# A change to a kernel

A Trainium2 kernel in raw Bass. Each change is traced through the code before it is run; then its result is given, and at the end why.

## The inputs

From the reference program:

~~~python
D_MODEL = 1024
BATCH = 1
SEQ = 128
DEPTH = 2
DEC_BATCH = 1
DEC_SEQ = 256
PAST_LEN = 128
GRID_W = 64
D_CONV = 512
CONV_K = 31
N_HEADS = 8
QK_NOPE = 64
QK_ROPE = 32
QK_DIM = QK_NOPE + QK_ROPE
V_DIM = 64
Q_LORA = 256
KV_LORA = 128
N_GROUPS = 4
EXPERTS_PER_GROUP = 4
N_EXPERTS = N_GROUPS * EXPERTS_PER_GROUP
TOP_K_IN_GROUP = 2
D_EXPERT = 256
ROPE_BASE = 10000.0
Q_BLOCK = 128
EPS = 1e-6
IN_W = 2 * D_CONV + Q_LORA + KV_LORA + QK_ROPE + 2 * D_MODEL
kernel_name = 'hybrid_conv_mla_hmoe_diffusion_step'
~~~

The reference program's inputs, by name, type and shape:

~~~text
x_prompt: float32 [1, 128, 1024]
x_sample: float32 [1, 256, 1024]
cache_ckv: float32 [1, 2, 128, 128]
cache_krope: float32 [1, 2, 128, 32]
c: float32 [1, 1024]
c_ctx: float32 [1024]
w_ada: float32 [2, 1024, 6144]
b_ada: float32 [2, 6144]
norm1: float32 [2, 1024]
w_in: float32 [2, 1024, 3488]
q_lora_norm: float32 [2, 256]
w_uq: float32 [2, 256, 768]
kv_lora_norm: float32 [2, 128]
w_ukv: float32 [2, 128, 1024]
q_norm: float32 [2, 96]
k_norm: float32 [2, 96]
w_o: float32 [2, 512, 1024]
conv_dw: float32 [2, 31, 512]
conv_dw_b: float32 [2, 512]
conv_ln_g: float32 [2, 512]
conv_ln_b: float32 [2, 512]
w_pw2: float32 [2, 512, 1024]
w_out: float32 [2, 1024, 1024]
norm2: float32 [2, 1024]
w_group: float32 [2, 1024, 4]
b_group: float32 [2, 4]
w_expert: float32 [2, 1024, 16]
b_expert: float32 [2, 16]
w1: float32 [2, 16, 1024, 256]
w3: float32 [2, 16, 1024, 256]
w2: float32 [2, 16, 256, 1024]
~~~

## The kernel

This version passes the check below. Parts that the changes do not touch are left out, as marked.

~~~python
from contextlib import ExitStack
import numpy as np
import concourse.bass as bass
from concourse import mybir
F32 = mybir.dt.float32
I32 = mybir.dt.int32
F32R = mybir.dt.float32r
ALU = mybir.AluOpType
ACT = mybir.ActivationFunctionType
AX_X = mybir.AxisListType.X
P = 128
LAYERS = 2
# ... lines 13 to 51 left out
def pre_stream(l):
    ada = iter([("ada", n) for n in range(ADA_FIRST, ADA_UNITS)])
    if l == 0:
        out = []
        for b in range(FIRST_STEPS):
            out += [("first", b), ("first", FIRST_STEPS + b)]
# ... lines 58 to 63 left out
    else:
        out = [next(ada) for _ in range(ADA_AHEAD)] + [("lat", 0), ("lat", 1), next(ada)]
        for c in range(KC):
            out += [("glu", c), next(ada)]
        out += [("uq", 0), ("ukv", 0)]
    for c in range(KD):
        out += [("gate", c)] + [next(ada) for _ in range(GATE_ADAS[l][c])]
    nxt = iter(range(ADA_FIRST))
    for name in ("wo", "pw2"):
        for c in range(2):
            out += [(name, c), ("next", next(nxt))]
    for c in range(4):
        out.append(("wout", c))
        out += [("next", next(nxt)) for _ in range(NEXT_WOUT[c])]
    assert not list(nxt)
    return out
PRE = [[e for e in pre_stream(l) if l < LAYERS - 1 or e[0] != "next"] for l in range(LAYERS)]
PRE_AT = [{e: n for n, e in enumerate(units)} for units in PRE]
PRE_UNITS = [len(units) for units in PRE]
PRE_BASE = [sum(PRE_UNITS[:l]) for l in range(LAYERS + 1)]
PAIR = 2
PAIRS = GROUPS // PAIR
PAIR_EXPERTS = PAIR * EPG
PAIR_UNITS = 3 * PAIR_EXPERTS
SPLIT = [e for e in PRE[0] if e[0] in ("lat", "glu", "gate", "wo", "pw2", "wout")]
SPLIT_AT = {e: n for n, e in enumerate(SPLIT)}
PRE_SPLITS = len(SPLIT)
EARLY_SPLITS = SPLIT_AT[("wo", 0)]
MOE_PLACES = 4
def place_of(n):
    if SPLIT_AT[("gate", 0)] <= n < EARLY_SPLITS:
        return (n - SPLIT_AT[("gate", 0)]) % 2
    return (n - EARLY_SPLITS + 2) % 3 if n >= EARLY_SPLITS else n % 3
def pair_stream():
    out = [("up", 0, 0), ("up", 0, 1)]
    for e in range(PAIR_EXPERTS - 1):
        out += [("up", e + 1, 0), ("up", e + 1, 1), ("down", e, 0)]
    return out + [("down", PAIR_EXPERTS - 1, 0)]
STREAM = pair_stream()
STREAM_AT = {e: n for n, e in enumerate(STREAM)}
_FIELDS = [("b_ada", 48), ("norm1", KD), ("norm2", KD), ("dw", KC * TAPS), ("dw_b", KC), ("ln_g", KC),
           ("ln_b", KC), ("q_lora", QL // P), ("kv_lora", 1), ("q_norm", QK), ("k_norm", QK),
           ("route_b", GROUPS + EXPERTS), ("route_w", KD * (GROUPS + EXPERTS)),
           ("cache_ckv", PAST), ("cache_kr", ROPE)]
FIELD = {}
NPAR = 0
for _n, _w in _FIELDS:
    FIELD[_n] = (NPAR, NPAR + _w)
    NPAR += _w
NR = GROUPS + EXPERTS
C_ID, C_ONE, C_TRI, C_SLOT, C_FOLD, C_ROPE, C_ORD, C_ADA = 0, 128, 256, 384, 512, 544, 544 + 64, 544 + 68
NCONST = C_ADA + 16
CONV_DIAG = 2 * KD - 3
CONV_PARTS = KD
QUAD = 32
QUADS = P // QUAD
CONV_GLU = [0, 8, 8, 10]
CONV_GATES = [12, 6, 6, 6, 6, 6, 6, 9]
BACK_BANKS = (2, 3, 6, 7, 0, 1, 4, 5)
BACK_EARLY = 3
QUARTERS = 4
def pair_steps(last):
    out = [("split", 3), ("split", 4), ("gate", 0), ("split", 5), ("turn", 0), ("split", 6)]
    for e in range(1, PAIR_EXPERTS - 1):
        out += [("gate", e), ("split", 3 * e + 4)]
        if e == EPG:
            out += [("sum", 0), ("sum", 1)]
        out += [("split", 3 * e + 5), ("turn", e)]
        if e == 2:
            out.append(("places", 0))
        out.append(("split", 3 * e + 6))
    out += [("gate", PAIR_EXPERTS - 1), ("split", PAIR_UNITS + 1), ("turn", PAIR_EXPERTS - 1)]
    out += [("gather", 0), ("gather", 1), ("split", PAIR_UNITS + 2), ("sum", 2), ("sum", 3), ("gather", 2),
            ("gather", 3), ("weights", 0)]
    return [(kind, n) for kind, n in out
            if not last or kind not in ("gather", "weights") and not (kind == "split" and n >= PAIR_UNITS)]
def adas_after(l, kind, c):
    n = PRE_AT[l][(kind, c)] + 1
    out = []
    while n < PRE_UNITS[l] and PRE[l][n][0] in ("ada", "next"):
        out.append(PRE[l][n])
        n += 1
# ... lines 146 to 151 stand in the diff
WEIGH_LAG = 6
STEPS = SCORES + WEIGH_LAG
PROBS = 7
TURNED = 4
SCORE_BANKS = (0, 1, 2)
TURN_BANKS = (3, 4, ADA_BANK)
WO_AHEAD = {SCORES: 0, SCORES + 2: 1, SCORES + 4: 2, STEPS - 1: 3}
def score_of(i):
    p, t, a = i // (2 * TT), i % (2 * TT) // 2, i % 2
    return 2 * p + a, t
def attention_steps():
    out = []
    for i in range(STEPS):
        if i < SCORES:
            out.append(("scores", i))
        if 0 <= i - TURN_LAG < SCORES:
            out.append(("turn", i - TURN_LAG))
        n = i - WEIGH_LAG
        if n >= 0 and n % 2:
            out.append(("weigh", n // 2))
        if i in WO_AHEAD:
            out.append(("wo", WO_AHEAD[i]))
    return out
def pre_jobs():
    jobs = []
    def add(name, index, taker, bank=None):
        if bank is None:
            bank = add.next
            add.next = (add.next + 1) % add.banks
        jobs.append((name, index, bank, taker))
    add.next, add.banks = 0, ADA_BANK
    add("ss", 0, "act")
    for t in range(TT):
        add("lat", t, "dve", 4 + t)
    for c in range(KC):
        add("glu_a", c, "dve")
        add("glu_b", c, "act")
        if c == LATT_AFTER:
            for n in range(3):
                add("latT", n, "dve")
    for j in range(QUADS):
        add("cpart", j, "act")
    for j in range(2 * TT):
        add("q", j, "act")
    for t in range(KT):
        add("k", t, "act")
        add("v", t, "act")
    add("csum", 0, "act")
    for c in range(KD):
        add("gate", 2 * c, "act")
        add("gate", 2 * c + 1, "act")
    add("mean", 0, "dve")
    for h in range(H):
        add("qT", h, "act")
    add("var", 0, "act")
    for h in range(H):
        add("kT", h, "act")
    for kind, n in attention_steps():
        if kind == "scores":
            add("s", n, "act", SCORE_BANKS[n % 3])
        elif kind == "turn":
            add("pT", n, "act" if n % 2 else "dve", TURN_BANKS[n % 3])
        elif kind == "weigh" and n % TT == TT - 1:
            add("oT", n // TT, "dve", 5 + n // TT % 2)
    add.next, add.banks = 0, ADA_BANK
    for c in range(KD):
        add("wo", c, "dve")
    add("srow", 0, "act")
    for c in range(KD):
        add("pw2", c, "dve")
    for c in range(KD):
        add("wout", c, "dve", c % 2)
        if 1 <= c <= HROW_EARLY:
            add("hrow", c - 1, "dve", 5 + (c - 1) % 2)
    add("lrow", 0, "act", 2)
    add("ss", 1, "act", 3)
    add("lg", 0, "dve", 4)
    for c in range(HROW_EARLY, KD):
        add("hrow", c, "dve", 5 + c % 2 if c < KD - 1 else 0)
    add("rank", 0, "dve", 3)
    return jobs
JOBS = pre_jobs()
JOB = {(n, i): k for k, (n, i, _, _) in enumerate(JOBS)}
FULL_JOBS = [j for j in JOBS if j[0] != "o"]
FULL = {(n, i): k for k, (n, i, _, _) in enumerate(FULL_JOBS)}
TAKEN = {}
for _who in ("act", "dve"):
    for _k, (_n, _i, _, _) in enumerate([j for j in JOBS if j[3] == _who]):
# ... lines 240 to 244 left out
def build(nc, wpre, wmoe, x0, cond, par_in, const_in, x_out, ckv_out, kr_out):
    ctx = ExitStack()
    with ctx:
        def sem(name):
            return ctx.enter_context(nc.semaphore(name))
# ... lines 250 to 268 left out
        const = place("const", NCONST)
# ... lines 270 to 289 left out
        rounds, before = counts[0:1, 0:LAYERS], counts[0:1, LAYERS:2 * LAYERS + 1]
# ... lines 291 to 409 left out
        ps = ctx.enter_context(nc.psum_tensor("ps", [P, 8, 512], F32))
        ident = const[:, C_ID:C_ID + P]
        ones = const[:, C_ONE:C_ONE + P]
        tri = const[:, C_TRI:C_TRI + P]
        slot_no = const[:, C_SLOT:C_SLOT + P]
        fold = const[:, C_FOLD:C_FOLD + QUAD]
        rope = const[:, C_ROPE:C_ROPE + 64].rearrange("p (t s a f) -> p t s a f", t=2, s=2, a=2)
        order4 = const[:, C_ORD:C_ORD + 4]
# ... lines 418 to 429 left out
        raw_used = sem("raw_used")
# ... lines 431 to 501 left out
        x_moe = sem("x_moe")
# ... lines 503 to 536 left out
        def ps_of(name, index=0):
            return ps[:, JOBS[JOB[(name, index)]][2], :]
# ... lines 539 to 557 left out
        def _(sp):
            sp.dma_start(cond_sb[:, :, :], cond).then_inc(loaded, 16)
            sp.dma_start(const[:, :], const_in).then_inc(loaded, 16)
# ... lines 561 to 575 left out
                    elif l > 0:
                        sp.wait_ge(split_lo, base + (n - SLOTS + 2))
                    sp.dma_start(slot(pre_slot(l, n)), wpre[PRE_BASE[l] + n]).then_inc(w_landed[pre_slot(l, n)], 16)
                def experts(i, pair, layers_first=False):
                    split_base = splits_before(sp, l, i)
                    for m in range(PAIR_UNITS):
                        at = moe_slot(l, m)
                        if layers_first and m < SLOTS:
                            wait_read(PRE_UNITS[l] - SLOTS + m)
                        else:
                            sp.wait_ge(split_lo, split_base + (PRE_SPLITS + m - SLOTS + 2))
                        sp.dma_start(slot(at), wmoe[l, pair, m]).then_inc(w_landed[at], 16)
                experts(done, 0, layers_first=True)
                for pair in range(1, PAIRS):
                    experts(done + pair, pair)
                sp.wait_ge(routed, l + 1)
                n = passes(sp, l)
                with sp.If(n > 1):
                    with sp.Fori(1, n) as p:
                        with sp.Fori(0, PAIRS) as pair:
                            experts(done + p * PAIRS + pair, pair)
                with sp.Else():
                    pass
            total = rounds_before(sp, LAYERS)
            for c in range(0, KD, 2):
                sp.wait_ge(x_moe, total * KD + (c + 2))
                sp.dma_start(x_out[:, c:c + 2, :], x[:, c:c + 2, :]).then_inc(x_stored, 16)
            sp.wait_ge(x_stored, 16 * KD // 2)
            sp.wait_ge(ckv_stored, 32 * LAYERS)
        @block.gpsimd
        def _(pool):
            pool.dma_start(par, par_in[0]).then_inc(par_loaded, 16)
            for l in range(LAYERS):
                pool.wait_ge(squares_added, l + 1)
                settle(pool)
                nc.gpsimd.memset(u[:, :, :], 0.0).then_inc(u_cleared, 1)
                pool.wait_ge(par_loaded, l * 16 + 16)
                pool.wait_ge(loaded, 32)
                nc.gpsimd.tensor_tensor(conv_diag, fold.unsqueeze(1).broadcast_to([P, TAPS, QUAD]),
                                        dw[:, 0, :].unsqueeze(2).broadcast_to([P, TAPS, QUAD]), ALU.mult
                                        ).then_inc(taps_spread, 1)
                wait_taken(pool, l, "latT", 2)
                pool.dma_start(ckv_out[l], ckvT[:, 0:CTX]).then_inc(ckv_stored, 16)
                pool.dma_start(kr_out[l], kr[:, 0, :]).then_inc(ckv_stored, 16)
                for i in range(SCORES):
                    n = CTX if score_of(i)[1] == 0 else LAT + PAST
                    pool.wait_ge(sums_inverted, l * SCORES + (i + 1))
                    nc.gpsimd.tensor_scalar(probs[i % PROBS][:, 0:n], probs[i % PROBS][:, 0:n], row_sum[:, i:i + 1], None,
                                            ALU.mult).then_inc(probs_scaled, 1)
                if l < LAYERS - 1:
                    pool.wait_ge(routed, l + 1)
                    pool.dma_start(par, par_in[l + 1]).then_inc(par_loaded, 16)
        @block.tensor
        def _(pe):
            mm = nc.tensor.matmul
            held = []
            def first(ins):
                if held:
                    ins.then_inc(held.pop(0), 1)
                return ins
            def transposes(out, srcs):
                for n, src in enumerate(srcs):
                    m = nc.tensor.transpose(out[:, n * P:(n + 1) * P], src, ident)
                    if n == 0 and len(srcs) > 1:
                        first(m)
                return m
            def product(out, lhs, rhs):
                n = len(lhs)
                for i in range(n):
                    m = mm(out, lhs[i], rhs[i], start=(i == 0), stop=(i == n - 1))
                    if i == 0 and n > 1:
                        first(m)
                return m
            def split_product(out, lhs, rhs, start=True, stop=True, await_chunk=None):
                n = len(lhs)
                for i, ((lh, ll), (rh, rl)) in enumerate(zip(lhs, rhs)):
                    if await_chunk is not None:
                        await_chunk(i)
                    for j, (a, b) in enumerate(((lh, rh), (lh, rl), (ll, rh))):
                        m = mm(out, a, b, start=(start and i == 0 and j == 0), stop=(stop and i == n - 1 and j == 2))
# ... lines 656 to 661 stand in the diff
                for c in range(2):
                    for j in range(4):
                        m = mm(ps[32 * j:32 * j + 32, ADA_BANK, 0:ADA_COLS], condp[:, 2 * j + c, at:at + 32], w[:, 2 * j + c, :],
                               start=(u == 0 and c == 0), stop=(u == units - 1 and c == 1))
                        if c == 0 and j == 0:
                            first(m)
                return m
            def ada_columns(batches):
                pe.wait_ge(ada_taken, batches)
                for c in range(2):
                    m = mm(ps[:, ADA_BANK, c * 32:(c + 1) * 32], ada_rows[:, c * P:(c + 1) * P], fold, start=True, stop=True)
                    if c == 0:
                        first(m)
                m.then_inc(adaT_full, 1)
            pe.wait_ge(loaded, 32)
            pe.wait_ge(condp_ready, 1)
            for l in range(LAYERS):
                done = rounds_before(pe, l)
                base = splits_before(pe, l, done)
                base16 = landed16(pe, done)
                def begin(name, index=0, source=None):
                    j = JOB[(name, index)]
                    bank = JOBS[j][2]
                    earlier = [(n, i) for n, i, b, _ in JOBS[:j] if b == bank][-1:] + ([source] if source else [])
                    last = {TAKEN[e][0]: e for e in sorted(earlier, key=lambda e: TAKEN[e][1])}
                    for e in last.values():
                        wait_taken(pe, l, *e)
                    return ps[:, bank, :]
                def raw_unit(kind, c):
                    at = PRE_AT[l][(kind, c)]
                    pe.wait_ge(w_landed[pre_slot(l, at)], base16 + turns_in(l, at))
                    return slot(pre_slot(l, at))
                def split_unit(kind, c, chunks, width=None):
                    n = SPLIT_AT[(kind, c)]
                    wait_made(pe, base, n)
                    used = chunks * width if width else UNIT
                    hi, lo = (v3(a[place_of(n)][:, 0:used], chunks) for a in (w_hi, w_lo))
                    return lambda a, b: [(hi[:, d, a:b], lo[:, d, a:b]) for d in range(chunks)]
                def pairs(hi, lo, chunks, a, b):
                    return [(hi[:, d, a:b], lo[:, d, a:b]) for d in range(chunks)]
                def first_rows(b, k):
                    if k == 0:
                        pe.wait_ge(adaT_taken, b)
                    m = ada_rows_of(raw_unit("first", k * FIRST_STEPS + b), k, 2)
                    if k == 1:
                        m.then_inc(ada_full, 1)
                    held.append(raw_used)
                def ada(entry):
                    kind, n = entry
                    first_unit, end = ADA_PARTS[kind]
                    w = raw_unit(kind, n)
                    if n == first_unit:
                        pe.wait_ge(adaT_taken, batches_before(l, kind))
                        if kind == "next":
                            wait_taken(pe, l, "pT", max(i for i in range(SCORES) if TURN_BANKS[i % 3] == ADA_BANK))
                        else:
                            pe.wait_ge(x_moe, done * KD + (BACK_BANKS.index(ADA_BANK) + 1))
                    m = ada_rows_of(w, n - first_unit, end - first_unit)
                    if n == end - 1:
                        m.then_inc(ada_full, 1)
                    held.append(raw_used)
                def square_sum():
                    out = begin("ss", 0)
                    pe.wait_ge(squares_added, l + 1)
                    mm(out[:, 0:TOK], ones, rs[:, 0:TOK], start=True, stop=True).then_inc(psum_full, 1)
                def latent(c, outs):
                    w = split_unit("lat", c // 4, 4, LAT_W)(0, LAT_W)
                    pe.wait_ge(h_ready, l * KD + (c + 1))
                    for t in range(TT):
                        m = split_product(outs[t][:, 0:LAT_W], pairs(h_hi, h_lo, KD, t * P, (t + 1) * P)[c:c + 1],
                                          w[c % 4:c % 4 + 1], start=(c == 0), stop=(c == KD - 1))
                        if c == KD - 1:
                            m.then_inc(psum_full, 1)
                    if c % 4 == 3:
                        held.append(split_used)
                if l == 0:
                    first_rows(0, 0)
                    square_sum()
                    first_rows(0, 1)
                    ada_columns(1)
                    outs = [begin("lat", t) for t in range(TT)]
                    for b in range(1, FIRST_STEPS):
                        first_rows(b, 0)
                        first_rows(b, 1)
                        ada_columns(b + 1)
                        latent(2 * b - 2, outs)
                        latent(2 * b - 1, outs)
                    latent(KD - 2, outs)
                    latent(KD - 1, outs)
# ... lines 751 to 758 stand in the diff
                        if c == LAT_ADA:
                            for e in adas_after(l, "lat", 1):
                                ada(e)
                tokens = pairs(h_hi, h_lo, KD, 0, TOK)
                for c in range(KC):
                    w = split_unit("glu", c, KD)
                    for half, name in enumerate(("glu_a", "glu_b")):
                        out = begin(name, c)
                        split_product(out[:, 0:TOK], w(half * P, (half + 1) * P), tokens).then_inc(psum_full, 1)
                    held.append(split_used)
                    for e in adas_after(l, "glu", c):
                        ada(e)
                    if c == LATT_AFTER:
                        for n in range(3):
                            out = begin("latT", n, source=("lat", TT - 1))
                            transposes(out, [cq[:, t, n * P:(n + 1) * P] if n < 2 else ckv[:, t, :] for t in range(TT)]
                                       ).then_inc(psum_full, 1)
                outs = [begin("cpart", j, source=("glu_a", 0)) for j in range(QUADS)]
                pe.wait_ge(taps_spread, l + 1)
                settle(pe)
                for tap in range(TAPS):
                    for j in range(QUADS):
                        rows, cols = slice(QUAD * j, QUAD * (j + 1)), slice(QUAD * (tap % QUADS), QUAD * (tap % QUADS + 1))
                        m = mm(outs[j][cols, 0:Z_W], conv_diag[rows, tap, :], u[rows, 0, tap:tap + Z_W],
                               start=(tap < QUADS), stop=(tap >= TAPS - QUADS))
                        if tap == TAPS - 1:
                            m.then_inc(psum_full, 1)
                w = raw_unit("uq", 0)
                for j in range(2 * TT):
                    t, half = divmod(j, 2)
                    out = begin("q", j, source=("latT", 1))
                    n = H * QK // 2
                    product(out[:, 0:n], [cqT[:, c, t * P:(t + 1) * P] for c in range(2)],
                            [w[:, c * H * QK + half * n:c * H * QK + (half + 1) * n] for c in range(2)]
                            ).then_inc(psum_full, 1)
                held.append(raw_used)
                w = raw_unit("ukv", 0)
                for t in range(KT):
                    for half, name in enumerate(("k", "v")):
                        out = begin(name, t, source=("latT", 2))
                        product(out[:, 0:512], [ckvT[:, t * P:(t + 1) * P]], [w[:, half * 512:(half + 1) * 512]]
                                ).then_inc(psum_full, 1)
                held.append(raw_used)
                out = begin("csum")
                wait_taken(pe, l, "cpart", QUADS - 1)
                for j in range(QUADS):
                    m = mm(out[QUAD * j:QUAD * (j + 1), 0:Z_W], fold, conv_parts[:, j, :], start=True, stop=True)
                m.then_inc(psum_full, 1)
                for c in range(KD):
                    w = split_unit("gate", c, KD)
                    for half in range(2):
                        out = begin("gate", 2 * c + half)
                        split_product(out[:, 0:TOK], w(half * P, (half + 1) * P), tokens).then_inc(psum_full, 1)
                    held.append(split_used)
                    for e in adas_after(l, "gate", c):
                        ada(e)
                out = begin("mean")
                pe.wait_ge(conv_done, l + 1)
                wait_taken(pe, l, "csum")
                product(out[:, 0:Z_W], [ones] * KC, [z[:, c, :] for c in range(KC)]).then_inc(psum_full, 1)
                for n, (name, tiles) in enumerate((("qT", TT), ("kT", KT))):
                    pe.wait_ge(qk_ready, l * 2 + (n + 1))
                    for hd in range(H):
                        out = begin(name, hd)
                        transposes(out[0:QK, :], [q[:, t, hd, :] if n == 0 else k[:, t, hd, :] for t in range(tiles)]
                                   ).then_inc(psum_full, 1)
                    if n == 0:
                        out = begin("var")
                        pe.wait_ge(z_squared, l + 1)
                        product(out[:, 0:Z_W], [ones] * KC, [u[:, c, HALF:HALF + Z_W] for c in range(KC)]
                                ).then_inc(psum_full, 1)
                        ada_columns(batches_before(l, "ada") + 1)
                def scores(i):
                    hd, t = score_of(i)
                    out = begin("s", i, source=("kT", hd))
                    keys = kT[0:QK, hd, 0:CTX] if t == 0 else kT[0:QK, hd, CTX:KEYS]
                    n = CTX if t == 0 else LAT + PAST
                    product(out[:, 0:n], [qT[0:QK, hd, t * P:(t + 1) * P]], [keys]).then_inc(psum_full, 1)
                def turn_probs(i):
                    hd, t = score_of(i)
# ... lines 839 to 842 left out
                    for b in range(1 if t == 0 else KT - 1):
                        m = nc.tensor.transpose(out[:, b * P:(b + 1) * P], probs[i % PROBS][:, b * P:(b + 1) * P], ident)
                    m.then_inc(psum_full, 1)
                def weigh(n):
# ... lines 847 to 851 left out
                    for b in range(blocks):
                        for a in range(2):
                            hd = 2 * p + a
                            m = mm(out[VD * a:VD * (a + 1), t * P:(t + 1) * P], v[:, k0 + b, hd * VD:(hd + 1) * VD],
# ... lines 856 to 873 left out
                    split_product(ps_of("wo", c)[:, 0:TOK], [(hi[:, a:b], lo[:, a:b])], pairs(oT_hi, oT_lo, 4, 0, TOK)[3:],
                                  start=False).then_inc(psum_full, 1)
                held.append(split_used)
                for e in adas_after(l, "wo", 0):
                    ada(e)
                def widen(name, n, rhs, await_first=None):
                    w = split_unit(name, n, len(rhs))
                    for c in range(4):
                        out = begin(name, n * 4 + c)
                        if c == 0 and await_first is not None:
                            await_first()
                        split_product(out[:, 0:TOK], w(c * P, (c + 1) * P), rhs).then_inc(psum_full, 1)
                    held.append(split_used)
                    for e in adas_after(l, name, n):
                        ada(e)
                widen("wo", 1, pairs(oT_hi, oT_lo, 4, 0, TOK))
                out = begin("srow")
                pe.wait_ge(shift_split, l + 1)
                transposes(out, [shift_flat[:, b * P:(b + 1) * P].bitcast(F32) for b in range(2)]).then_inc(psum_full, 1)
                values = pairs(cT_hi, cT_lo, KC, 0, TOK)
                widen("pw2", 0, values, lambda: pe.wait_ge(conv_act, l + 1))
                widen("pw2", 1, values)
                def turn_rows(c):
                    out = begin("hrow", c)
                    pe.wait_ge(xa_ready, l * KD + (c + 1))
                    transposes(out, [xa[:, c, t * P:(t + 1) * P] for t in range(TT)]).then_inc(psum_full, 1)
                def logit_tile(c, a, stop):
                    j = c % QUADS
                    pe.wait_ge(xa_ready, l * KD + (c + 1 if a == 0 else 1))
                    n = FIELD["route_w"][0] + c * NR
                    return mm(ps_of("lrow")[QUAD * j:QUAD * (j + 1), a:XW], par[:, n:n + QUAD], xa[:, c, a:XW],
                              start=(c < QUADS), stop=stop)
                def behind_wout(c):
                    if 1 <= c <= HROW_EARLY:
                        turn_rows(c - 1)
                    if c == 4:
                        begin("lrow")
                        for n in range(QUADS):
                            logit_tile(n, 0, False)
                    if c == 6:
                        logit_tile(4, 0, True)
                        logit_tile(5, 0, True)
                        logit_tile(7, TOK, True)
                        if l < LAYERS - 1:
                            ada_columns(batches_before(l, "next") + 1)
                tokens = pairs(h_hi, h_lo, KD, 0, TOK)
                for c in range(KD):
                    n, half = divmod(c, 2)
                    if half == 0:
                        w = split_unit("wout", n, KD)
                    out = begin("wout", c)
                    split_product(out[:, 0:TOK], w(half * P, (half + 1) * P), tokens,
                                  await_chunk=(lambda i: pe.wait_ge(merged, l * KD + (i + 1))) if c == 0 else None
                                  ).then_inc(psum_full, 1)
                    if half == 1:
                        held.append(split_used)
                        for e in adas_after(l, "wout", n):
                            ada(e)
                    behind_wout(c)
                logit_tile(6, 0, True).then_inc(psum_full, 1)
                out = begin("ss", 1)
                pe.wait_ge(sums_ready, l + 1)
                for t in range(TT):
                    first(mm(out[:, t:t + 1], rs[:, t * P:(t + 1) * P], ones[:, 0:1], start=(t == 0), stop=False))
                pe.wait_ge(sq_ready, l * 2 * KD + 2 * KD)
                for t in range(TT):
                    m = mm(out[:, t:t + 1], h[:, KD - 1, t * P:(t + 1) * P], ones[:, 0:1], start=False, stop=(t == TT - 1))
                m.then_inc(psum_full, 1)
                out = begin("lg")
                pe.wait_ge(xa_ready, l * KD + KD)
                for t in range(TT):
                    mm(out[:, t * NR:(t + 1) * NR], xa[:, KD - 1, t * P:(t + 1) * P], route_w[:, KD - 1, :],
                       start=(t == 0), stop=False)
                wait_taken(pe, l, "lrow")
                for t in range(TT):
                    mm(out[:, t * NR:(t + 1) * NR], lrow[:, t * P:(t + 1) * P], fold[:, 0:NR], start=False, stop=False)
                for st in range(2):
                    n = (TT + st) * NR
                    m = mm(out[:, n:n + NR], lrow[:, TOK + st:TOK + st + 1].broadcast_to([P, P]), fold[:, 0:NR],
                           start=False, stop=(st == 1))
# ... lines 954 to 959 stand in the diff
                mm(out[:, 0:n], tri, oh_g.rearrange("p t g -> p (t g)"), start=True, stop=False)
# ... lines 961 to 966 stand in the diff
                wait_taken(pe, l, "srow")
                if l < LAYERS - 1:
                    pe.wait_ge(adaT_taken, batches_before(l, "next") + 1)
                settle(pe)
                def gather_weights(i):
                    n = EPG + 1
                    for b in range(PAIR):
                        m = product(ps[:, 7, FE + b * n:FE + (b + 1) * n], [pick[:, t, b * P:(b + 1) * P].bitcast(F32) for t in range(TT)],
                                    [cwr[:, t, :] for t in range(TT)])
                    m.then_inc(cwg_full, 1)
                def place_sums(i):
                    pe.wait_ge(pick_ready, i * PAIR + PAIR)
                    for t in range(TT):
                        m = mm(ps[:, 3, 0:PAIR * P], rms_rows[:, t, :], pick[:, t, :], start=(t == 0), stop=(t == TT - 1))
                        if t == 0:
                            first(m)
                    m.then_inc(ind_full, 1)
                def gather(i, quarter):
                    if quarter >= 2:
                        pe.wait_ge(hg_dve, i * QUARTERS + (quarter - 1))
                    for c in range(2):
                        out = ps[:, 4 + quarter % 2, c * PAIR * P:(c + 1) * PAIR * P]
                        f = 2 * quarter + c
                        for t in range(TT):
                            for part, src in enumerate((hrow_hi, hrow_lo)):
                                mm(out, src[:, t, f * P:(f + 1) * P], pick[:, t, :],
                                   start=(c + t + part == 0), stop=False)
                    if quarter == 0:
                        pe.wait_ge(ind_taken, i + 1)
                    for c in range(2):
                        out = ps[:, 4 + quarter % 2, c * PAIR * P:(c + 1) * PAIR * P]
                        rows = slice(QUAD * quarter, QUAD * (quarter + 1))
                        m = mm(out, srow[rows, c, :], places_sum[rows, :], start=False, stop=(c == 1))
                    m.then_inc(hg_full, 1)
                def pair_round(i, leads, last):
                    mbase = pe.snap(splits_before(pe, l, i) + PRE_SPLITS)
                    nxt = pe.snap(i + 1)
                    ex0 = pe.snap(i * PAIR_EXPERTS)
                    def up(e, half):
                        m = STREAM_AT[("up", e, half)]
                        at = e // EPG * P
                        wait_made(pe, mbase, m)
                        if e == 0:
                            pe.wait_ge(hg_dve, i * QUARTERS + (2 * half + 2))
                        if half == 0:
                            if e < 2:
                                pe.wait_ge(x_moe, i * KD + (BACK_BANKS.index(2 + e) + 1))
                            else:
                                pe.wait_ge(hm_ready, ex0 + (e - 1))
                        hi, lo = v3(w_hi[m % MOE_PLACES], 4), v3(w_lo[m % MOE_PLACES], 4)
                        m = split_product(
                            ps[:, 2 + e % 2, :], [(hg_hi[:, 4 * half + d, at:at + P], hg_lo[:, 4 * half + d, at:at + P])
                                                   for d in range(4)],
                            [(hi[:, d, :], lo[:, d, :]) for d in range(4)], start=(half == 0), stop=(half == 1))
                        if half == 1:
                            m.then_inc(hid_full, 1)
                        held.append(split_used)
                    def turn(e):
                        pe.wait_ge(hm_ready, ex0 + (e + 1))
                        if e == 0:
                            pe.wait_ge(x_moe, i * KD + KD)
                        if e >= 2:
                            pe.wait_ge(hT_taken, ex0 + (e - 1))
                        transposes(ps[:, 6 + e % 2, :], [hm[:, e % 2, b * P:(b + 1) * P] for b in range(2)]
                                   ).then_inc(hT_full, 1)
                    def down(e):
                        m = STREAM_AT[("down", e, 0)]
                        wait_made(pe, mbase, m)
                        pe.wait_ge(hT_taken, ex0 + (e + 1))
                        if e == EPG:
                            pe.wait_ge(y_dve, i * (2 * PAIR) + 2)
                        hi, lo = v3(w_hi[m % MOE_PLACES], 2), v3(w_lo[m % MOE_PLACES], 2)
                        for half in range(2):
                            a, b = half * 512, (half + 1) * 512
                            m = split_product(
                                ps[:, half, :], [(hT_hi[:, e % 2, c, :], hT_lo[e % 2][:, c, :]) for c in range(2)],
                                [(hi[:, c, a:b], lo[:, c, a:b]) for c in range(2)],
                                start=(e % EPG == 0), stop=(e % EPG == EPG - 1))
                        m.then_inc(w2_done, 1)
                        held.append(split_used)
                    def back(c, b):
                        if b == 1 and c in (0, KD // 2):
                            pe.wait_ge(y_dve, i * (2 * PAIR) + (2 + c // (KD // 2) + 1))
                        out = ps[:, BACK_BANKS[c], 0:TOK]
                        first(mm(out, y_hi[b][:, c * P:(c + 1) * P], pickT[b], start=(b == 0), stop=False))
                        m = mm(out, y_lo[b][:, c * P:(c + 1) * P], pickT[b], start=False, stop=(b == PAIR - 1))
# ... lines 1053 to 1059 left out
                    for e in range(PAIR_EXPERTS):
# ... lines 1061 to 1063 left out
                        if e == 1:
                            for b in range(PAIR):
                                transposes(ps[:, 4 + b, :], [pick[:, t, b * P:(b + 1) * P].bitcast(F32) for t in range(TT)]
# ... lines 1067 to 1084 left out
                    for c in range(BACK_EARLY, KD):
                        bank = BACK_BANKS[c]
                        if not last and bank in (7, 4, 5):
                            if bank == 7:
                                pe.wait_ge(cwg_taken, nxt + 1)
                            else:
                                pe.wait_ge(hg_dve, nxt * QUARTERS + (bank - 1))
# ... lines 1092 to 1105 left out
        def _(act):
# ... lines 1107 to 1119 left out
            for l in range(LAYERS):
# ... lines 1121 to 1280 left out
                def gathered(i, quarter):
                    act.wait_ge(hg_full, i * QUARTERS + (quarter + 1))
                    af(hg_hi[:, 2 * quarter:2 * quarter + 2, :], v3(ps[:, 4 + quarter % 2, :], 2), ACT.Copy
                       ).then_inc(hg_hi_done, 1)
                def sums_placed(i):
                    act.wait_ge(ind_full, i + 1)
                    af(places_sum, ps[:, 3, 0:PAIR * P], ACT.Copy).then_inc(ind_taken, 1)
# ... lines 1288 to 1295 left out
                def pair_round(i, last):
# ... lines 1297 to 1299 left out
                    def places(_):
                        for b in range(PAIR):
                            act.wait_ge(pickT_full, i * PAIR + (b + 1))
                            af(pickT[b], ps[:, 4 + b, 0:TOK], ACT.Copy).then_inc(pickT_taken, 1)
                    def silu(e):
# ... lines 1305 to 1309 left out
                        af(hs[:, e % 2, :], ps[:, 2 + e % 2, 0:FE], ACT.Silu, scale=cwg[:, e // EPG, EPG:EPG + 1]).then_inc(silu_done, 1)
                    def hT(e):
# ... lines 1312 to 1314 left out
                        af(hT_hi[:, e % 2, :, :], v3(ps[:, 6 + e % 2, 0:FE], 2), ACT.Copy).then_inc(hT_hi_done, 1)
                    def total(n):
                        b, half = divmod(n, 2)
                        act.wait_ge(w2_done, ex0 + (b + 1) * EPG)
                        af(y_hi[b][:, half * 512:(half + 1) * 512], ps[:, half, :], ACT.Copy).then_inc(y_hi_done, 1)
# ... lines 1320 to 1342 left out
        def _(dve):
# ... lines 1344 to 1367 left out
            def ada_copy(batches):
                dve.wait_ge(ada_full, batches)
                copy(ada_rows, ps[:, ADA_BANK, 0:ADA_COLS]).then_inc(ada_taken, 1)
            def ada_finish(batches, out, bias, units):
                dve.wait_ge(adaT_full, batches)
                src = ps[:, ADA_BANK, 0:64].rearrange("p (c u s) -> p c u s", c=2, s=2)[:, :, 0:units, :]
# ... lines 1374 to 1376 left out
            def first_finish(b):
                dve.wait_ge(adaT_full, b + 1)
                src = ps[:, ADA_BANK, 0:64].rearrange("p (c u s) -> p c u s", c=2, s=2)[:, :, 0:2, :]
                out = mod[:, 0:2 * ADA_FIRST, :].rearrange("p (k b c) s -> p b c k s", k=2, c=2)[:, b]
                bias = const[:, C_ADA:C_ADA + 2 * ADA_FIRST].rearrange("p (k b c) -> p b c k", k=2, c=2)[:, b]
# ... lines 1382 to 1384 left out
            for l in range(LAYERS):
# ... lines 1386 to 1460 left out
                def conv_taps(chunks, n):
                    for _ in range(n):
# ... lines 1463 to 1622 left out
                chain(vs(shift_flat, const[:, 0:KD * SHIFT_ROWS], 0.0, None, ALU.mult))
# ... lines 1624 to 1701 left out
                mark(vs(rms_flat, const[:, 0:TT * P], 0.0, None, ALU.mult))
# ... lines 1703 to 1759 left out
                def weighed(i):
                    dve.wait_ge(cwg_full, i + 1)
                    copy(cwg, ps[:, 7, FE:FE + PAIR * (EPG + 1)].rearrange("p (b n) -> p b n", b=PAIR)).then_inc(cwg_taken, 1)
                def gathered(i, quarter):
                    dve.wait_ge(hg_hi_done, i * QUARTERS + (quarter + 1))
                    lower(hg_lo[:, 2 * quarter:2 * quarter + 2, :], v3(ps[:, 4 + quarter % 2, :], 2),
# ... lines 1766 to 1772 left out
                def pair_round(i, pair, last):
# ... lines 1774 to 1776 left out
                    def gated(e):
# ... lines 1778 to 1782 left out
                        stt(hm[:, e % 2, :], hs[:, e % 2, :], cwg[:, e // EPG, e % EPG:e % EPG + 1], ps[:, 2 + e % 2, FE:2 * FE],
                            ALU.mult, ALU.mult).then_inc(hm_ready, 1)
                    def hT(e):
                        dve.wait_ge(hT_hi_done, ex0 + (e + 1))
                        lower(hT_lo[e % 2], v3(ps[:, 6 + e % 2, 0:FE], 2), hT_hi[:, e % 2, :, :]
                              ).then_inc(hT_taken, 1)
                    def places(_):
# ... lines 1790 to 1792 left out
                    def total(n):
# ... lines 1794 to 1796 left out
                        lower(y_lo[b][:, lo512:hi512], ps[:, half, :], y_hi[b][:, lo512:hi512]).then_inc(y_dve, 1)
# ... lines 1798 to 1804 left out
                    for c, bank in enumerate(BACK_BANKS):
                        dve.wait_ge(back_full, i * KD + (c + 1))
                        for st, (a, b) in enumerate(((0, CTX), (CTX, TOK))):
                            m = stt(x[:, c, a:b], ps[:, bank, a:b], mod[:, 40 + c, st:st + 1], x[:, c, a:b],
# ... lines 1809 to 1836 left out
def _pre_units(w, l):
# ... lines 1838 to 1843 left out
    by = {"lat": np.concatenate([_unit(latent[:, n]) for n in range(2)]), "glu": _fold(glu, 256),
          "gate": _fold(w_in[:, i3:], 256), "uq": _unit(_fold(w["w_uq"][l], H * QK)[0]), "ukv": _unit(ukv),
          "pw2": _fold(w["w_pw2"][l], 512), "wo": _fold(w["w_o"][l], 512), "wout": _fold(w["w_out"][l], 256),
          "ada": _fold(w["w_ada"][l], ADA_COLS), "first": _fold(w["w_ada"][l], ADA_COLS), "next": _fold(w["w_ada"][(l + 1) % LAYERS], ADA_COLS)}
# ... lines 1848 to 1856 left out
def _params(w, l):
# ... lines 1858 to 1870 left out
    return np.concatenate([parts[n] for n, _ in _FIELDS], axis=1)
# ... lines 1872 to 1906 left out
~~~

## The check

Each version is built for the chip and then run in the instruction-level simulator with its race detector on. The run must end, and the outputs must be finite and agree with the reference within bounds. A version can fail by a data race, a semaphore race, a deadlock, NaN or inf, wrong values, a read of memory that it has not written, or a refusal by the build. The simulator fills memory that was never written with NaN and refuses most reads of bytes that still belong to an earlier tile. The race detector takes semaphore waits and drains, with what follows from them, as order. Queue order serves between TensorE's matmuls and transposes, except in the row-tile case below; on another engine it does not order a compute instruction's write after an earlier compute instruction's read, whatever the distance. It also counts as data races, when nothing orders them, two engines on one PSUM bank and 32-partition quadrant, reads included; two matmuls from different row tiles of one tiling mode into one bank and quadrant; and two Pool instructions in which different Q7 cores both read or both write the same 16 partitions, the cores being counted from each operand's start partition. A wait on an engine's compute instruction covers its earlier compute instructions. Most reads of SBUF or PSUM bytes last written under another tensor's name are refused, padding included.

## Change 1, to the kernel above

~~~diff
--- before.py
+++ after.py
@@ -146,6 +146,7 @@
     return out
 LATT_AFTER = 2
 HROW_EARLY = 5
+BUSY_BANK = 1
 SHIFT_ROWS = 32
 SCORES = H * TT
 TURN_LAG = 4
@@ -656,6 +657,9 @@
                         if i == 0 and j == 0:
                             first(m)
                 return m
+            def stay_busy(bank, n):
+                for _ in range(n):
+                    first(mm(ps[:, bank, :], ident, const[:, 0:512], start=True, stop=True))
             def ada_rows_of(w, u, units):
                 w = v3(w, KD)
                 at = COND_AT - 2 * u
@@ -751,8 +755,10 @@
                 else:
                     for e in PRE[l][:ADA_AHEAD - 1]:
                         ada(e)
+                    stay_busy(BUSY_BANK, 4)
                     square_sum()
                     ada(PRE[l][ADA_AHEAD - 1])
+                    stay_busy(BUSY_BANK, 4)
                     outs = [begin("lat", t) for t in range(TT)]
                     for c in range(KD):
                         latent(c, outs)
@@ -954,6 +960,7 @@
                 m.then_inc(psum_full, 1)
                 for c in range(HROW_EARLY, KD):
                     turn_rows(c)
+                stay_busy(BUSY_BANK, 1)
                 out = begin("rank")
                 pe.wait_ge(onehot_ready, l + 1)
                 n = TT * GROUPS
@@ -961,6 +968,7 @@
                 mm(out[:, GROUPS:n], ones, oh_sum[:, 0:TT - 1, :].rearrange("p t g -> p (t g)"), start=False, stop=True)
                 mm(out[:, n:n + GROUPS], ones, oh_sum[:, TT - 1, :], start=True, stop=True).then_inc(psum_full, 1)
                 assert not held
+                stay_busy(BUSY_BANK, 4)
                 pe.wait_ge(routed, l + 1)
                 n = passes(pe, l)
                 wait_taken(pe, l, "rank")
~~~

### Trace

1. Hunks, in order.
 - `BUSY_BANK = 1`: a new constant.
 - `stay_busy(bank, n)`: n matmuls, `ident` stationary, `const[:, 0:512]` moving, into all of `ps[:, bank, :]`, each through `first`, which may attach an increment from `held`.
 - Layer 1 prologue (`else` of `l == 0`): four writes of bank 1 before `square_sum()`, four after the next `ada`.
 - Before `begin("rank")`: one write of bank 1.
 - After `assert not held`, before `routed`: four writes of bank 1.

2. Are the operands legal and written? C_ADA = 612, so NCONST = 628 and columns 0:512 lie inside `const`: identity, ones, tri, slot numbers. PE waits `loaded` at 32 before the layer loop, covering both the `cond` and `const` DMAs. The printed uses of `const` on DVE only read it. The output is 512 fp32 columns, exactly one 2 KiB bank; `start=True` clears its bits. All 128 rows are used, so no row tiling arises. Operands close.

3. Does `first` disturb semaphores? After an `ada`, `held` contains `raw_used`; the first filler matmul takes it. The Trainium skill's TensorE page says matmuls complete in program order, so this later matmul's completion covers the matmuls that read the slot. Each instruction takes at most one pop, and total increments are unchanged. Before `rank`, `split_used` from wout was already popped by `turn_rows(5)` at the latest. Since `assert not held` precedes the last site, nothing is popped there. Closed.

4. Filler before `rank`, wanting bank 1. The job table gives `wout` bank `c % 2`, so wout 7 is the last bank 1 job, taken by DVE. Later jobs use 5, 6, 2, 3, 4 and 0. Could DVE still be reading wout 7? `turn_rows(7)` just before waits `xa_ready >= l*8 + 8`, the eighth chunk, a value built from wout 7's product. The increment's line is left out, but the chunk depends on that result. No conflict is shown here.

5. Filler after `rank`. No job touched bank 1 since step 4. Its next writer is `down(0)`, half 1, also PE, with `start=True` from `e % EPG == 0`; queue order covers PE against PE, and the sums are restarted. Values close.

6. Layer 1 prologue, first filler. Who used bank 1 last? In the last MoE round `down` wrote half 1 there, then `back` wrote `BACK_BANKS = (2, 3, 6, 7, 0, 1, 4, 5)`: c = 5 goes to bank 1. DVE reads it in `for c, bank in enumerate(BACK_BANKS)`: `back_full` wait, then two `stt(x[:, c, a:b], ps[:, bank, a:b], ...)` per chunk. Trips: c=0 bank 2, c=3 bank 7, c=5 bank 1, c=7 bank 5. `x_moe` counts chunks; SP's `x_moe >= total*KD + (c + 2)` before storing chunks c and c+1 confirms the count. A free bank 1 therefore needs `x_moe >= done*8 + 6`.

7. What has PE waited for at that point? The `ada` calls over `PRE[1][:ADA_AHEAD - 1]` wait `x_moe >= done*KD + (BACK_BANKS.index(ADA_BANK) + 1)`. ADA_BANK is assigned in an omitted part. As the modulus of the rotating banks and the third turn bank it fits 7, whose index is 3: the wait is `done*8 + 4`. That covers banks 2, 3, 6, 7 only. DVE may still be on c = 4 or c = 5.

8. Does another wait cover c = 5? `adaT_taken >= batches_before(l, "ada")` concerns batches already taken in layer 0. `raw_unit` waits `w_landed`; its DMA follows slot releases such as `split_lo`. For these leading units the printed formula `base + (n - SLOTS + 2)` points to earlier splits, not to back reads; part of that SP code is left out. The next wait implying all of x is `squares_added >= l + 1`, inside `square_sum`, which comes after the filler. Previously that wait stood before PE touched any bank other than ADA_BANK. Nothing printed orders the filler after DVE's bank 1 read.

9. Does the gap also allow damage? A filler matmul clears and overwrites bank 1 columns 0:512, including 0:TOK, which holds chunk 5. If PE gets there first, x chunk 5 takes constants. If it overlaps, both engines are on one bank and all quadrants, which the PSUM page names as a collision. The detector counts the missing order itself, whatever the timing of the `ada` matmuls.

10. Second filler in the prologue: `square_sum` has waited `squares_added >= 2`, and those squares need every x chunk, so bank 1 is free. The first later writer of bank 1, `glu_a` 0, is PE with `start=True`. Closed.

11. Ranking: the layer 0 sites run first and close. The fault met first is the layer 1 filler before `square_sum`: a PE write of bank 1 against DVE's back read, with an `x_moe` wait of +4 where +6 is needed. Wrong values are only a possible consequence. Deadlock is not suggested, since no wait was added. The forecast is a data race on PSUM bank 1.

Verdict before the run: it fails with a data race (chance of passing: 6 in 100).

### Result

The version failed with a data race.

~~~text
PsumBankConflict: PSUM bank conflict (core 0): PE WRITE(ps) and the earlier DVE READ(ps) both use PSUM bank 1, partitions 0-31, and nothing orders them: the earlier instruction is DVE instruction #612 and engine PE is only synchronized with DVE instructions through #608.
Prior Instruction I-10869 : DVE TensorScalarPtr out=[dt.float32@x_50_set+2048:[[3072, 128], [1, 256]]] in=[dt.float32@ps_set+640:[[4096, 128], [1, 256]], dt.float32@mod_57_set+91:[[96, 128], [1, 1]], dt.float32@x_50_set+2048:[[3072, 128], [1, 256]]] op0=AluOpType.mult reverse0=False op1=AluOpType.add reverse1=False apply_transpose=False is_tensor_scalar_addr=False is_scalar_tensor_tensor=True is_tensor_tensor_scan=False negate_second_output=False  update:S[x_moe]++1
Current Instruction I-4511 :  PE Matmult out=[dt.float32@ps_set+512:[[4096, 128], [1, 512]]] in=[dt.float32@const_52_set:[[628, 128], [1, 512]], dt.float32@const_52_set:[[628, 128], [1, 128]]] start_tensor_calc=True stop_tensor_calc=True tile_size=(128, 128) tile_position=(0, 0)  update:S[raw_used]++1
~~~

## Trying a fix

Steps 6 to 8 found this fault. `ps_set+640` is bank 1, column 128; `x_50_set+2048` is chunk 5, column 128. At two DVE instructions per chunk, #612 ends chunk 5 and #608 ends chunk 3: the wait of +4. The PE line's `S[raw_used]++1` marks the filler's first matmul; +6 is missing.

~~~diff
--- before.py
+++ after.py
@@ -756,4 +756,5 @@
                     for e in PRE[l][:ADA_AHEAD - 1]:
                         ada(e)
+                    pe.wait_ge(x_moe, done * KD + (BACK_BANKS.index(BUSY_BANK) + 1))
                     stay_busy(BUSY_BANK, 4)
                     square_sum()
~~~

`BACK_BANKS.index(1) + 1` is 6, so PE waits for both reads of chunk 5, #611 and #612, before it writes bank 1, and the filler stays ahead of `square_sum()`. The wait delays the `raw_used` increment, but that increment formerly came after the stronger `squares_added` wait, and every `back` matmul is already issued, so no cycle appears. The remaining risk is the filler before `rank`, which rests on `xa_ready` covering the DVE read of `wout` 7. Chance of passing: 90 in 100.

The patched version passed the check.

The run passed with every filler call on bank 1, the one before `rank` included, though it was not run on a chip. The wait cures the fault and adds no more order than bank 1 needs. It gives up filling while DVE is still at chunks 4 and 5, so the first call covers a shorter part of the gap before `square_sum()`. The printed code shows no other place to mend.

## Why change 1 failed

The deciding rule, that two engines on one bank and quadrant must be ordered, comes from the message and the Trainium skill's PSUM page. Before the change, `squares_added` stood before any PE write in layer 1 outside ADA_BANK and protected bank 1. By that page a chip can be harmed too, if the accesses overlap: the collision raises an error and readers mostly get wrong data.

The trace in hindsight. The forecast was right, by the real cause. Steps 6 and 7 decided it, and both hold.

Step 7 inferred ADA_BANK as 7 because its assignment is left out; the message supports index 3, two chunks short. Step 8 rested partly on left-out SP code for the leading units, and the message confirms that no other path orders the pair. Step 4 leaned on left-out lines for `xa_ready`; the patched version keeps that filler and the one of step 5 on bank 1, so the check accepts both.

To carry over. When a PE write to a PSUM bank is added, find where that bank stands in the order of the other engine's earlier accesses and compare it with the count that the preceding waits really reach. A wait sized for one bank covers only the banks read up to that one.
